# A change to a kernel

A Trainium2 kernel in raw Bass. Each change is traced through the code before it is run; then its result is given, and at the end why.

## The inputs

From the reference program:

~~~python
D_MODEL = 1024
BATCH = 1
SEQ = 1024
DEPTH = 2
N_MIXERS = 2
N_LRU_LAYERS = (DEPTH + N_MIXERS - 1) // N_MIXERS
N_ATTN_LAYERS = DEPTH // N_MIXERS
N_META = 16
GRID_W = 64
RMS_EPS = 1e-6
D_RNN = D_MODEL
LRU_BLOCKS = 8
LRU_BLOCK_W = D_RNN // LRU_BLOCKS
CONV_W = 4
CONV_PAD_LEFT = 2
LRU_C = 8.0
HEAD_DIM = 128
N_HEADS = D_MODEL // HEAD_DIM
N_KV_HEADS = 2
GQA_GROUP = N_HEADS // N_KV_HEADS
ROPE_AXIS_DIM = HEAD_DIM // 2
ROPE_PAIRS = ROPE_AXIS_DIM // 2
ROPE_THETA = 10000.0
Q_BLOCK = 128
QKV_DIM = (N_HEADS + 2 * N_KV_HEADS) * HEAD_DIM
D_FF = -(-(8 * D_MODEL) // (3 * 256)) * 256
kernel_name = "bidir_hybrid_rglru_axial_gqa_swiglu"
_drawn_inputs = setup_inputs
def setup_inputs(seed: int = 0) -> dict:
    key = jax.random.key(seed)
    ks = jax.random.split(key, 18)
    f32 = jnp.float32
    nrm = lambda k, shape, fan_in: jax.random.normal(k, shape, f32) * (fan_in ** -0.5)
    x = jax.random.normal(ks[0], (BATCH, SEQ, D_MODEL), f32)
    meta_tokens = jax.random.normal(ks[1], (N_META, D_MODEL), f32)
    norm_gains = 1.0 + 0.02 * jax.random.normal(ks[2], (DEPTH, 4, D_MODEL), f32)
    lru_w_in = nrm(ks[3], (N_LRU_LAYERS, D_MODEL, 2 * D_RNN), D_MODEL)
    lru_conv_w = nrm(ks[4], (N_LRU_LAYERS, CONV_W, D_RNN), CONV_W)
    lru_conv_b = 0.01 * jax.random.normal(ks[5], (N_LRU_LAYERS, D_RNN), f32)
    lru_gate_w = nrm(ks[6], (N_LRU_LAYERS, 2, 2, LRU_BLOCKS, LRU_BLOCK_W, LRU_BLOCK_W), LRU_BLOCK_W)
    lru_gate_b = 0.01 * jax.random.normal(ks[7], (N_LRU_LAYERS, 2, 2, D_RNN), f32)
    a_c = jax.random.uniform(ks[8], (N_LRU_LAYERS, 2, D_RNN), f32, 0.9, 0.999)
    s = a_c ** (1.0 / LRU_C)
    lru_lambda = jnp.log(s) - jnp.log1p(-s)
    lru_w_out = nrm(ks[9], (N_LRU_LAYERS, D_RNN, D_MODEL), D_RNN)
    attn_w_qkv = nrm(ks[10], (N_ATTN_LAYERS, D_MODEL, QKV_DIM), D_MODEL)
    attn_q_gain = 1.0 + 0.02 * jax.random.normal(ks[11], (N_ATTN_LAYERS, HEAD_DIM), f32)
    attn_k_gain = 1.0 + 0.02 * jax.random.normal(ks[12], (N_ATTN_LAYERS, HEAD_DIM), f32)
    attn_w_out = nrm(ks[13], (N_ATTN_LAYERS, N_HEADS * HEAD_DIM, D_MODEL), N_HEADS * HEAD_DIM)
    ffn_w_in = nrm(ks[14], (DEPTH, D_MODEL, 2 * D_FF), D_MODEL)
    ffn_w_out = nrm(ks[15], (DEPTH, D_FF, D_MODEL), D_FF)
    return {"x": x, "meta_tokens": meta_tokens, "norm_gains": norm_gains,
            "lru_w_in": lru_w_in, "lru_conv_w": lru_conv_w, "lru_conv_b": lru_conv_b,
            "lru_gate_w": lru_gate_w, "lru_gate_b": lru_gate_b, "lru_lambda": lru_lambda,
            "lru_w_out": lru_w_out, "attn_w_qkv": attn_w_qkv, "attn_q_gain": attn_q_gain,
            "attn_k_gain": attn_k_gain, "attn_w_out": attn_w_out,
            "ffn_w_in": ffn_w_in, "ffn_w_out": ffn_w_out}
def setup_inputs(seed=0):
    import zlib
    import numpy as np
    out = dict(_drawn_inputs(seed))
    spreads = {}
    factors = {'lru_gate_b': 8.0, 'attn_q_gain': 8.0, 'attn_k_gain': 8.0}
    for name, (base, spread) in spreads.items():
        noise = np.random.default_rng([zlib.crc32(name.encode()), seed]).standard_normal(out[name].shape)
        drawn = base * np.exp(spread * noise) if base else spread * noise
        out[name] = __import__('jax').numpy.asarray(drawn.astype(out[name].dtype))
    for name, factor in factors.items():
        out[name] = (out[name] * factor).astype(out[name].dtype)
    return out
~~~

## The kernel

This version passes the check below. Parts that the changes do not touch are left out, as marked.

~~~python
from contextlib import ExitStack, contextmanager
import numpy as np
import concourse.bass as bass
from concourse import mybir
ALU = mybir.AluOpType
ACT = mybir.ActivationFunctionType
AX_X = mybir.AxisListType.X
F32 = mybir.dt.float32
F32R = mybir.dt.float32r
P = 128
D_MODEL = 1024
F = D_MODEL // P
N_META, SEQ = 16, 1024
REAL = N_META + SEQ
CHUNKS = 3
CW = 348
TOKENS = CHUNKS * CW
PAD = TOKENS - REAL
# ... lines 19 to 22 left out
CONV_W, CONV_LEFT = 4, 2
HEADS, KV_HEADS = 8, 2
GROUP = HEADS // KV_HEADS
HEAD_DIM = 128
QT = 9
QW = TOKENS // QT
UNIT = 1024
WRING = 3
GAIN = 0
CONVW = GAIN + 2 * 4 * F
CONVB = CONVW + CONV_W * F
GATEB = CONVB + F
# ... lines 35 to 38 left out
U_LRU = 0
U_LRU_OUT = U_LRU + 3 * F
U_FFN0 = U_LRU_OUT + F
FFN_UNITS = 3 * FF
U_QKV = U_FFN0 + FFN_UNITS
U_ATT_OUT = U_QKV + HEADS + 2 * KV_HEADS
U_FFN1 = U_ATT_OUT + F
# ... lines 46 to 76 stand in the diff
    def after(self, name, i=0):
        return self.base + self.names.index(name) + 1 + len(self.names) * i
    def did(self, name, instruction):
        assert self.names[self.at % len(self.names)] == name, (name, self.names[self.at % len(self.names)])
        self.at += 1
        instruction.then_inc(self.sem, 1)
def trunk(nc, h0, params, rope, weights, out, spill):
    with ExitStack() as ctx:
        made = {}
        def sem(name):
            made[name] = ctx.enter_context(nc.semaphore(name))
            return made[name]
        def keep(name, shape, dt):
            return ctx.enter_context(nc.sbuf_tensor(name, shape, dt))
        @contextmanager
        def overlay():
            with ExitStack() as own:
                yield lambda name, shape, dt: own.enter_context(nc.sbuf_tensor(name, shape, dt))
        prm = keep("prm", [P, PARAMS], F32)
        ones = keep("ones", [P, P], F32)
        ident = keep("ident", [P, P], F32)
# ... lines 98 to 103 stand in the diff
        fr, rr = [], []
        for n in range(4):
            with overlay() as sb:
                fr.append(sb(f"region{n}", [P, F, TOKENS], F32))
# ... lines 108 to 120 left out
        with ExitStack() as att:
            vlo = att.enter_context(nc.sbuf_tensor("vlo", [P, QT, KV_HEADS * HEAD_DIM], F32R))
            with overlay() as sb:
                cossin = sb("cossin", [P, 2, TOKENS], F32)
                hg = sb("hg", [P, TOKENS], F32)
                hs = sb("hs", [P, TOKENS], F32)
                hsq = sb("hsq", [P, TOKENS], F32)
                hroot = sb("hroot", [P, CHUNKS, CW], F32)
# ... lines 129 to 134 stand in the diff
        banks = [ctx.enter_context(nc.psum_tensor(f"bank{s}", [P, 512], F32)) for s in range(2)]
        main_full = [sem(f"main_full{s}") for s in range(2)]
        main_free = [sem(f"main_free{s}") for s in range(2)]
        aux_full = [sem(f"aux_full{s}") for s in range(2)]
        aux_free = [sem(f"aux_free{s}") for s in range(2)]
# ... lines 140 to 147 left out
        sp_v = Steps(sem("sp_v"), [f"s{n}" for n in range(23)])
        sp_a = Steps(sem("sp_a"), ["exp"])
# ... lines 150 to 171 left out
            return (Steps(sem(f"{tag}_split_v"), ["lo"]), Steps(sem(f"{tag}_split_a"), ["hi"]),
                    Steps(sem(f"{tag}_v"), [f"sum{m}" for m in range(1, F)]),
                    Steps(sem(f"{tag}_a"), [f"copy{m}" for m in range(F)]))
        out_st = [out_steps("lo0"), out_steps("lo1")]
        def ffn_steps(tag):
            return (Steps(sem(f"{tag}_v"), ["lo_a", "lo_b"]), Steps(sem(f"{tag}_a"), ["hi_a", "hi_b"]),
                    Steps(sem(f"{tag}_sv"), [f"sum{m}" for m in range(1, F)]),
                    Steps(sem(f"{tag}_sa"), [f"sq{m}" for m in range(F)]), sem(f"{tag}_zero"))
# ... lines 180 to 182 left out
        for j in range(HN):
# ... lines 184 to 187 left out
            for jj in ([j - 1] if j else []):
                qkv_vn += [f"rec{jj}_{c}" for c in range(CHUNKS)] + [f"fin{jj}"]
                if jj >= HEADS:
                    qkv_vn += [f"dup{jj}", f"klo{jj}"]
            qkv_vn += [f"cos{j}", f"sin{j}", f"rope{j}"]
# ... lines 193 to 204 stand in the diff
        def over_f(tile):
            return tile.unsqueeze(1).broadcast_to([P, F, CW])
        def gain(layer, which, f):
            n = GAIN + (layer * 4 + which) * F + f
            return prm[:, n:n + 1]
        norms = [
            (A_T0, 0, None, 1, 2, None, (0, 0)),
            (A_T1, 3, 0, 1, 2, (0, 1), (0, 2)),
            (A_T2, 1, 0, 2, 3, (0, 3), (1, 0)),
            (A_T3, 0, 1, 2, 3, (1, 1), (1, 2)),
            (A_T4, 2, 1, None, None, (1, 3), None),
        ]
# ... lines 217 to 222 stand in the diff
            eng.dma_start(prm[:, :], params).then_inc(loaded, 16)
            for c in range(CHUNKS):
                eng.dma_start(fr[0][:, :, rows[c]], h0[:, :, rows[c]]).then_inc(loaded, 16)
            def load(n, i=None):
                slot, turn = ring(n, WRING, i, WRING)
                wait(eng, w_ready[slot], turn)
                which = n if i is None else n + i * WRING
                eng.dma_start(raw[:, slot, :], weights[which, :, :]).then_inc(raw_full[slot], 16)
# ... lines 231 to 237 left out
            t_v = t_steps[4][0]
            for c in range(CHUNKS):
                eng.wait_ge(t_v.sem, t_v.after(f"h{c}_{F - 1}"))
                eng.dma_start(out[:, :, rows[c]], fr[norms[4][1]][:, :, rows[c]]).then_inc(out_done, 16)
# ... lines 242 to 247 stand in the diff
            eng.wait_ge(const_ready, 3)
            nc.gpsimd.affine_select(out=ident[:, :], in_=ident[:, :], compare_op=ALU.not_equal, fill=1.0, base=0,
                                    pattern=[[-1, P]], channel_multiplier=1).then_inc(const_ready, 1)
            ahead = {(U_LRU + 2) % WRING: 1}
            def split(n, i=None):
                slot, turn = ring(n, WRING, i, WRING)
                first = isinstance(turn, int) and turn == 0
                wait(eng, raw_full[slot], 16 * (turn + 1))
                if not first:
                    wait(eng, w_free[slot], turn + ahead.get(slot, 0))
                eng.sem_inc(split_begun, 1)
                nc.gpsimd.tensor_scalar(whi[:, slot, :], raw[:, slot, :], 1.0, None, ALU.mult).then_inc(hi_done, 1)
                wait(eng, hi_done, n + 1 if i is None else n + i * WRING + 1)
                nc.gpsimd.tensor_tensor(wlo[:, slot, :], raw[:, slot, :], whi[:, slot, :].bitcast(F32),
                                        ALU.subtract).then_inc(w_ready[slot], 1)
            def units(a, b):
                turns = (b - a) // WRING
                if turns > 1:
                    with eng.Fori(0, turns) as i:
                        for n in range(WRING):
                            split(a + n, i)
                    a += turns * WRING
                for n in range(a, b):
                    split(n)
            def u_lo(t):
                v, a, g = t_steps[t]
                lo = rr[norms[t][4]]
                for c in range(CHUNKS):
# ... lines 276 to 283 stand in the diff
            units(at, UNITS)
        @block.tensor
        def _(eng):
            held = [(U_LRU + 2) % WRING]
            def mm(out_, lhs, rhs, start, stop):
                ins = nc.tensor.matmul(out_, lhs, rhs, start=start, stop=stop)
                return ins
            def free_held(ins):
                if held:
                    ins.then_inc(w_free[held.pop(0)], 1)
            def job(n, i, per, parts, chunk_ready=None, unit=None, unit_per=0, width=CW, after_k=None):
                slot, turn = main(n, i, per)
                wait(eng, main_free[slot], turn)
                if unit is not None:
                    for u in unit:
                        s, t = ring(u, WRING, i, unit_per)
                        wait(eng, w_ready[s], t + 1)
                for c in range(CHUNKS):
                    if chunk_ready is not None:
                        chunk_ready(c)
                    todo = parts(c)
                    for k, (sh, sl, mh, ml) in enumerate(todo):
                        if after_k is not None:
                            after_k(c, k)
                        dst = slots[slot][0:sh.shape[1], c, 0:width]
                        last = k == len(todo) - 1
                        a = mm(dst, sh, mh, k == 0, False)
                        if k == 0:
                            free_held(a)
                        b = mm(dst, sh, ml, False, False)
                        d = mm(dst, sl, mh, False, last)
                d.then_inc(main_full[slot], 1)
# ... lines 316 to 322 left out
            def norm(t):
                base, h, m, hi, lo, g1, g0 = norms[t]
                v, a, g = t_steps[t]
                if m is not None:
                    s = out_st[t // 2][2] if t in (1, 3) else ffn_st[t // 2 - 1][2]
                    eng.wait_ge(s.sem, s.after(f"sum{F - 1}"))
                    for c in range(CHUNKS):
                        b, turn = aux(base + c)
# ... lines 331 to 394 left out
            def head_sum(j):
                for c in range(CHUNKS):
                    b, turn = aux(A_QKV + j * CHUNKS + c)
# ... lines 398 to 408 left out
            for t in range(VJOBS):
                uv = [U_QKV + HN, U_QKV + HN + 1]
                def v_parts(c, t=t):
                    tok = slice((CHUNKS * t + c) * QW, (CHUNKS * t + c + 1) * QW)
                    parts = []
                    for k in range(F):
                        s = uv[k // 4] % WRING
                        col = slice((k % 4) * 256, (k % 4 + 1) * 256)
                        parts.append((rr[2][:, k, tok], rr[3][:, k, tok], whi[:, s, col], wlo[:, s, col]))
                    return parts
                job(J_QKV + HN + t, None, 0, v_parts, unit=uv, width=KV_HEADS * HEAD_DIM)
                if t == 0:
# ... lines 421 to 490 stand in the diff
            norm(4)
        @block.scalar
        def _(eng):
            act = nc.scalar.activation
            def full(n, i=None, per=0):
                s, t = main(n, i, per)
                eng.wait_ge(main_full[s], t + 1)
                return s
            def norm(t):
                base, h, m, hi, lo, g1, g0 = norms[t]
                v, a, g = t_steps[t]
                def sqrt(n, c):
                    b, turn = aux(n)
                    eng.wait_ge(aux_full[b], turn + 1)
                    act(root[:, c, :], banks[b][:, 0:CW], ACT.Sqrt, bias=eps[:, 0:1], scale=1.0 / D_MODEL).then_inc(aux_free[b], 1)
# ... lines 506 to 511 left out
                def sq(c):
# ... lines 513 to 516 left out
                    if c:
                        b, turn = aux(base + c - 1)
                        eng.wait_ge(aux_full[b], turn + 1)
                    a.did(f"sq{c}", act(squares[:, :, :], fr[h][:, :, rows[c]], ACT.Square))
                def high(c):
                    eng.wait_ge(v.sem, v.after(f"u{c}_{F - 1}"))
                    a.did(f"hi{c}", act(rr[hi][:, :, rows[c]], scaled[:, :, :], ACT.Copy))
# ... lines 524 to 541 left out
            with eng.Fori(0, F) as i:
# ... lines 543 to 545 left out
                _, t = main(J_LRU, i, 6)
                eng.wait_ge(main_free[s], t + 1)
                eng.wait_ge(v.sem, v.after("ix1", i) - len(lru_vn))
                a.did("tap0", act(xc[:, :], xpad[:, 0:TOKENS], ACT.Identity, bias=prm[:, bass.ds(i + CONVB, 1)],
                                  scale=prm[:, bass.ds(i + CONVW, 1)]))
# ... lines 551 to 555 left out
                for g in range(4):
                    s = full(J_LRU + 2 + g, i, 6)
                    act(chunked(rt[:, g, :]), slots[s][:, :, 0:CW], ACT.Sigmoid,
                        bias=prm[:, bass.ds(i + (GATEB + g * F), 1)]).then_inc(main_free[s], 1)
                for d in range(2):
                    s, t = main(J_LRU + 2 + 2 * d, i, 6)
                    eng.wait_ge(main_free[s], t + 1)
# ... lines 563 to 570 left out
                    a.did(f"root{d}", act(rt[:, 6 + d, :], rt[:, 6 + d, :], ACT.Sqrt))
            def mixer_out(layer):
                u0, j0, src, hi, lo, m, back = outs[layer]
                sv, sa, v, a = out_st[layer]
# ... lines 575 to 583 stand in the diff
                eng.wait_ge(h_spilled, 16 * (1 + 2 * layer))
                eng.dma_start(fr[back][:, :, :], spill).then_inc(h_back, 16)
                for n in range(F):
                    s = full(j0 + n)
                    a.did(f"copy{n}", act(chunked(fr[m][:, n, :]), slots[s][:, :, 0:CW], ACT.Copy))
                    if n > 1:
                        eng.wait_ge(v.sem, v.after(f"sum{n - 1}"))
                    act(chunked(sqtile[:, :] if n else sumsq[:, :]), slots[s][:, :, 0:CW], ACT.Square).then_inc(main_free[s], 1)
            def ffn(layer):
                u0, j0, hi, lo, mid, acc, back = ffns[layer]
                v, a, sv, sa, zero = ffn_st[layer]
                def silu(n, i, u_before):
                    s = full(j0 + n, i, 12)
                    if u_before is not None:
                        sb, tb = main(j0 + u_before, i, 12)
                        wait(eng, main_free[sb], tb + 1)
                    act(chunked(fr[mid][:, 4, :]), slots[s][:, :, 0:CW], ACT.Silu).then_inc(main_free[s], 1)
                def high(x, n, i):
                    s, t = main(j0 + n, i, 12)
                    eng.wait_ge(main_free[s], t + 1)
                    a.did(f"hi_{x}", act(rr[mid][:, 2 * (x == "b"), :], fr[mid][:, 5, :], ACT.Copy))
# ... lines 605 to 615 left out
                eng.dma_start(fr[back][:, :, :], spill).then_inc(h_back, 16)
                for f in range(F):
                    s, t = main(j0 + FFN_JOBS - F + f)
                    eng.wait_ge(main_free[s], t + 1)
                    if f > 1:
                        eng.wait_ge(sv.sem, sv.after(f"sum{f - 1}"))
# ... lines 622 to 625 left out
            norm(2)
            eng.wait_ge(t_steps[2][2].sem, t_steps[2][2].after("lo2"))
            eng.dma_start(cossin[:, :, :], rope).then_inc(tables_in, 16)
# ... lines 629 to 636 stand in the diff
                    eng.wait_ge(aux_full[b], turn + 1)
                    if j:
                        eng.wait_ge(v.sem, v.after(f"rec{j - 1}_{c}"))
                    act(hroot[:, c, :], banks[b][:, 0:CW], ACT.Sqrt, bias=eps[:, 0:1], scale=1.0 / HEAD_DIM).then_inc(aux_free[b], 1)
# ... lines 641 to 646 left out
            for j in range(HN):
# ... lines 648 to 656 left out
                act(chunked(hsq[:, :]), slots[s][:, :, 0:CW], ACT.Square).then_inc(main_free[s], 1)
                eng.wait_ge(a.sem, a.after(f"g{j}"))
                for q in range(4):
                    a.did(f"swap{j}_{q}", act(hs[32 * q:32 * q + 32, :], hg[32 * (q ^ 1):32 * (q ^ 1) + 32, :], ACT.Copy))
            v_high(0)
            head_roots(HN - 1)
# ... lines 663 to 708 stand in the diff
            norm(4)
        @block.vector
        def _(eng):
            vec = nc.vector
            def full(n, i=None, per=0):
                s, t = main(n, i, per)
                eng.wait_ge(main_full[s], t + 1)
                return s
# ... lines 717 to 739 left out
            def norm(t):
                base, h, m, hi, lo, g1, g0 = norms[t]
                v, a, g = t_steps[t]
                def recip(n, c, name):
                    b, turn = aux(n)
# ... lines 745 to 815 left out
                    eng.wait_ge(sa.sem, sa.after("hi", i))
                    sv.did("lo", vec.tensor_tensor(rr[lo][:, i, :], fr[src][:, i, :], rr[hi][:, i, :].bitcast(F32), ALU.subtract))
# ... lines 818 to 823 left out
            def ffn(layer):
                u0, j0, hi, lo, mid, acc, back = ffns[layer]
                v, a, sv, sa, zero = ffn_st[layer]
                vec.memset(fr[acc][:, :, :], 0.0).then_inc(zero, 1)
                def mult(n, i, split=None):
# ... lines 829 to 840 left out
                def add(n, f, i):
# ... lines 842 to 856 left out
                def square_sum(f):
                    eng.wait_ge(sa.sem, sa.after(f"sq{f}"))
                    if f > 1:
                        eng.wait_ge(sv.sem, sv.after(f"sum{f - 1}"))
# ... lines 861 to 867 left out
            norm(1)
            ffn(0)
            norm(2)
# ... lines 871 to 878 stand in the diff
            def head_norm(j):
                for c in range(CHUNKS):
                    b, turn = aux(A_QKV + j * CHUNKS + c)
# ... lines 882 to 888 stand in the diff
                if j >= HEADS:
                    eng.wait_ge(v.sem, v.after(f"fin{j}"))
                    v.did(f"dup{j}", vec.tensor_copy(kf[:, REAL:TOKENS], kf[:, 0:PAD]))
# ... lines 892 to 894 left out
            def v_low(t):
                s = full(J_QKV + HN + t)
                eng.wait_ge(a.sem, a.after(f"v{t}"))
                vec.tensor_tensor(vlo[0:QW, 3 * t:3 * t + 3, :], slots[s][0:QW, :, 0:256],
                                  vhi[0:QW, 3 * t:3 * t + 3, :].bitcast(F32), ALU.subtract).then_inc(main_free[s], 1)
            for j in range(HN):
# ... lines 901 to 904 left out
                v.did(f"sin{j}", vec.tensor_tensor(hs[:, :], hs[:, :], cossin[:, 1, :], ALU.mult))
                eng.wait_ge(v.sem, v.after(f"sin{j}"))
                v.did(f"rope{j}", vec.tensor_tensor(head_row(j), hg[:, :], hs[:, :], ALU.add))
            v_low(0)
# ... lines 909 to 963 stand in the diff
            norm(4)
def unit_of(w, c0, cols=P):
    k = w.shape[0] // P
    return w[:, c0:c0 + cols].reshape(k, P, cols).transpose(1, 0, 2).reshape(P, k * cols)
def lay_out_weights(lru_w_in, lru_gate_w, lru_w_out, attn_w_qkv, attn_w_out, ffn_w_in, ffn_w_out):
    units = []
# ... lines 970 to 973 left out
        units.append(np.concatenate([g, g], axis=1))
    units += [unit_of(lru_w_out[0], n * P) for n in range(F)]
    def ffn(layer):
# ... lines 977 to 979 left out
        got = up(0) + up(1)
# ... lines 981 to 992 left out
def rope_tables():
# ... lines 994 to 1001 left out
    for axis in range(2):
        for half in range(2):
            at = axis * 64 + half * 32
# ... lines 1005 to 1013 left out
    cols = [a["norm_gains"].reshape(8 * F, P), a["lru_conv_w"].reshape(CONV_W * F, P), a["lru_conv_b"].reshape(F, P),
            a["lru_gate_b"].reshape(4 * F, P), a["lru_lambda"].reshape(2 * F, P), a["attn_q_gain"].reshape(1, P),
            a["attn_k_gain"].reshape(1, P)]
# ... lines 1017 to 1026 left out
    got = np.asarray(r.results[0]["out_dram"])
    return np.ascontiguousarray(got.transpose(2, 1, 0).reshape(TOKENS, D_MODEL)[N_META:REAL])[None]
~~~

## The check

Each version is built for the chip and then run in the instruction-level simulator with its race detector on. The run must end, and the outputs must be finite and agree with the reference within bounds. A version can fail by a data race, a semaphore race, a deadlock, NaN or inf, wrong values, a read of memory that it has not written, or a refusal by the build. The simulator fills memory that was never written with NaN and refuses most reads of bytes that still belong to an earlier tile.

## Change 1, to the kernel above

~~~diff
--- before.py
+++ after.py
@@ -46,31 +46,40 @@
 UNITS = U_FFN1 + FFN_UNITS
 FFN_JOBS = 2 * FF + (FF // 2) * F
 VJOBS = QT // 3
-J_LRU = 0
+J_LRU = 2
 J_LRU_OUT = J_LRU + 6 * F
 J_FFN0 = J_LRU_OUT + F
 J_QKV = J_FFN0 + FFN_JOBS
 J_ATT = J_QKV + HEADS + KV_HEADS + VJOBS
 J_ATT_OUT = J_ATT + QT * HEADS
 J_FFN1 = J_ATT_OUT + F
-ATT_AUX = HEADS * 3 + KV_HEADS
 A_T0 = 0
 A_T1 = A_T0 + CHUNKS
 A_T2 = A_T1 + 2 * CHUNKS
 A_QKV = A_T2 + 2 * CHUNKS
-A_ATT = A_QKV + (HEADS + KV_HEADS) * CHUNKS
-A_T3 = A_ATT + QT * ATT_AUX
+A_T3 = A_QKV + (HEADS + KV_HEADS) * CHUNKS
 A_T4 = A_T3 + 2 * CHUNKS
+TURNED = HEADS * CHUNKS + KV_HEADS
+BEFORE = ((A_T3 + 1) // 2, A_T3 // 2)
 def ring(n, size, i=None, per=0):
     assert per % size == 0
     return n % size, n // size + (0 if i is None else i * (per // size))
 def main(n, i=None, per=0):
     return ring(n, 2, i, per)
-def aux(n, i=None, per=0):
-    return ring(n, 2, i, per)
+def aux(n):
+    bank, turn = ring(n, 2)
+    return bank, turn + (0 if n < A_T3 else QT * (KV_HEADS if bank else TURNED))
+def turned(k, i):
+    return BEFORE[0] + k + TURNED * i
+def summed(kv, i):
+    return BEFORE[1] + kv + KV_HEADS * i
 def wait(eng, sem, value):
     if not isinstance(value, int) or value > 0:
         eng.wait_ge(sem, value)
+def turned_unit(u, t):
+    return CHUNKS * u + t + (u > 1) + (u > 5)
+SUMS_AFTER = {1: CHUNKS * 2, 5: CHUNKS * 6 + 1}
+VALUES_AT = {0: ([], [], [0, 1]), 1: ([], [2], [3]), 2: ([4], [5], []), 3: ([6], [7], [8])}
 class Steps:
     def __init__(self, sem, names, base=0):
         self.sem, self.names, self.base, self.at = sem, list(names), base, 0
@@ -98,6 +107,7 @@
         eps = keep("eps", [P, 1], F32)
         sp = keep("softplus", [P, 6, 2 * F], F32)
         stat = keep("stat", [P, 2, 8], F32)
+        rsum = keep("rsum", [P, HEADS, 1], F32)
         raw = keep("raw", [P, WRING, UNIT], F32)
         whi = keep("whi", [P, WRING, UNIT], F32R)
         wlo = keep("wlo", [P, WRING, UNIT], F32R)
@@ -129,6 +139,8 @@
                 hrstd = sb("hrstd", [P, CHUNKS, CW], F32)
             with overlay() as sb:
                 prob = sb("prob", [P, 2, TOKENS], F32)
+                turn_f = sb("turn_f", [P, 2, CHUNKS, CW], F32)
+                recips = sb("recips", [P, GROUP * QW], F32)
                 qsh = sb("qsh", [P, HEADS, QW], F32R)
                 qsl = sb("qsl", [P, HEADS, QW], F32R)
         slots = [ctx.enter_context(nc.psum_tensor(f"slot{s}", [P, CHUNKS, 512], F32)) for s in range(2)]
@@ -193,12 +205,45 @@
         qkv_an += ["v0", f"khi{HN - 1}", "v1", "v2"]
         qkv_vn += [f"rec{HN - 1}_{c}" for c in range(CHUNKS)] + [f"fin{HN - 1}", f"dup{HN - 1}", f"klo{HN - 1}"]
         qkv_a, qkv_v = Steps(sem("qkv_a"), qkv_an), Steps(sem("qkv_v"), qkv_vn)
-        att_a = Steps(sem("att_a"), [f"{n}{u}" for u in range(HEADS) for n in ("e", "qh", "hi0_", "hi1_", "hi2_")], base=2)
-        att_v = Steps(sem("att_v"), [f"{n}{u}" for u in range(HEADS) for n in ("mx", "neg", "ql", "sum", "rcp", "scale")],
-                      base=7 + 6 * HEADS)
-        end_a = Steps(sem("att_end_a"), [f"{n}{u}" for u in range(HEADS) for n in ("e", "hi0_", "hi1_", "hi2_")
-                                         if n != "e" or u < HEADS - 1])
-        end_v = Steps(sem("att_end_v"), [f"{n}{u}" for u in range(HEADS - 1) for n in ("mx", "neg", "sum", "rcp", "scale")])
+        def att_steps(tag, names, last):
+            got = []
+            for u in range(HEADS):
+                for n in names:
+                    ahead = {"mx": 2, "e": 1, "sum": 1, "rcp": 1}.get(n.rstrip("_").rstrip("012") if n[0] == "e" else n, 0)
+                    if last and (n in ("qh", "ql") or u + ahead >= HEADS):
+                        continue
+                    got.append(f"{n}{u}")
+            return Steps(sem(tag), got)
+        A_NAMES = ("qh", "e0_", "e1_")
+        V_NAMES = ("hi0_", "hi1_", "ql", "mx", "hi2_", "sum", "rcp")
+        G_NAMES = ("lo0_", "lo1_", "lo2_")
+        att_a, end_a = att_steps("att_a", A_NAMES, False), att_steps("att_end_a", A_NAMES, True)
+        att_v, end_v = att_steps("att_v", V_NAMES, False), att_steps("att_end_v", V_NAMES, True)
+        att_g = att_steps("att_g", G_NAMES, False)
+        first_a = Steps(sem("att_first_a"), ["qh", "e0", "e1"])
+        first_v = Steps(sem("att_first_v"), ["ql", "pad", "mx0", "sum0", "rcp0", "mx1"])
+        def is_last(i):
+            return isinstance(i, int) and i == QT - 1
+        def max_done(k, i):
+            if isinstance(i, int) and i == 0 and k < 2:
+                return first_v.sem, first_v.after(f"mx{k}")
+            if k < 2:
+                return att_v.sem, att_v.after(f"mx{k + 6}", i - 1)
+            st = end_v if is_last(i) else att_v
+            return st.sem, st.after(f"mx{k - 2}", 0 if is_last(i) else i)
+        def recip_done(k, i):
+            if isinstance(i, int) and i == 0 and k < 1:
+                return first_v.sem, first_v.after("rcp0")
+            if k < 1:
+                return att_v.sem, att_v.after("rcp7", i - 1)
+            st = end_v if is_last(i) else att_v
+            return st.sem, st.after(f"rcp{k - 1}", 0 if is_last(i) else i)
+        def slice_done(k, i):
+            if k >= HEADS:
+                return att_v.sem, att_v.after(f"ql{k - HEADS}", i)
+            if isinstance(i, int) and i == 0:
+                return first_v.sem, first_v.after("ql")
+            return att_v.sem, att_v.after(f"ql{k}", i - 1)
         rows = [slice(c * CW, (c + 1) * CW) for c in range(CHUNKS)]
         def chunked(tile):
             return tile.rearrange("p (c w) -> p c w", c=CHUNKS)
@@ -217,6 +262,11 @@
         ffns = [(U_FFN0, J_FFN0, 1, 2, 3, 0, 1), (U_FFN1, J_FFN1, 2, 3, 0, 1, 2)]
         outs = [(U_LRU_OUT, J_LRU_OUT, 3, 1, 2, 0, 3), (U_ATT_OUT, J_ATT_OUT, 0, 2, 3, 1, 0)]
         SP_BASE = {1: 0, 2: 1, 3: 2}
+        def flat(region):
+            return region[:, :, :].rearrange("p f t -> p (f t)")
+        vhi = flat(rr[1])[:, 4 * TOKENS:4 * TOKENS + QT * 256].rearrange("p (k d) -> p k d", k=QT)
+        PT = [[flat(rr[r])[:, kv * QT * GROUP * QW:(kv + 1) * QT * GROUP * QW]
+               .rearrange("p (k h q) -> p k h q", k=QT, h=GROUP) for r in (2, 3)] for kv in range(KV_HEADS)]
         block = ctx.enter_context(nc.Block())
         @block.sync
         def _(eng):
@@ -242,6 +292,9 @@
             eng.wait_ge(out_done, 16 * CHUNKS)
         @block.gpsimd
         def _(eng):
+            for s in range(2):
+                eng.sem_inc(main_full[s], 1)
+                eng.sem_inc(main_free[s], 1)
             nc.gpsimd.memset(ones[:, :], 1.0).then_inc(const_ready, 1)
             nc.gpsimd.memset(eps[:, :], EPS).then_inc(const_ready, 1)
             nc.gpsimd.memset(ident[:, :], 0.0).then_inc(const_ready, 1)
@@ -276,8 +329,24 @@
                     eng.wait_ge(a.sem, a.after(f"hi{c}"))
                     g.did(f"lo{c}", nc.gpsimd.tensor_tensor(
                         lo[:, :, rows[c]], scaled[:, :, :], rr[norms[t][3]][:, :, rows[c]].bitcast(F32), ALU.subtract))
+            def attention_lo():
+                def tile_steps(i):
+                    for u in range(HEADS):
+                        for t in range(CHUNKS):
+                            st = end_v if is_last(i) else att_v
+                            eng.wait_ge(st.sem, st.after(f"hi{t}_{u}", 0 if is_last(i) else i))
+                            hi, lo = (PT[u // GROUP][x][0:QW, 3 * t:3 * t + 3, u % GROUP, :] for x in range(2))
+                            att_g.did(f"lo{t}_{u}", nc.gpsimd.tensor_tensor(
+                                lo, turn_f[0:QW, u % 2, t, :].rearrange("p (k q) -> p k q", k=3), hi.bitcast(F32), ALU.subtract))
+                with eng.Fori(0, QT - 1) as i:
+                    tile_steps(i)
+                tile_steps(QT - 1)
             at = 0
             for t, until in ((0, U_LRU + 3), (1, U_FFN0 + 2), (2, U_QKV + 1), (3, U_FFN1 + 2)):
+                if t == 3:
+                    units(at, U_ATT_OUT + 1)
+                    at = U_ATT_OUT + 1
+                    attention_lo()
                 units(at, until)
                 at = until
                 u_lo(t)
@@ -421,70 +490,75 @@
                     head_squares_ready(HN - 1)
                     head_sum(HN - 1)
             release(*uv)
-            KH = lambda kv: (rr[1][:, kv, :], rr[1][:, 2 + kv, :])
-            flat1 = rr[1][:, :, :].rearrange("p f t -> p (f t)")
-            vhi = flat1[:, 4 * TOKENS:4 * TOKENS + QT * 256].rearrange("p (k d) -> p k d", k=QT)
-            PT = [[rr[r][:, :, :].rearrange("p f t -> p (f t)")[:, kv * QT * GROUP * QW:(kv + 1) * QT * GROUP * QW]
-                   .rearrange("p (k h q) -> p k h q", k=QT, h=GROUP) for r in (2, 3)] for kv in range(KV_HEADS)]
-            def scores(u, i):
-                wait(eng, att_v.sem, slice_ready(u, i))
-                kh, kl = KH((u % HEADS) // GROUP)
-                job(J_ATT + u, i, HEADS, lambda c: [(qsh[:, u % HEADS, :], qsl[:, u % HEADS, :], kh[:, rows[c]], kl[:, rows[c]])])
-            def slice_ready(u, i):
-                if u < HEADS:
-                    return 1 if i is None else att_v.after(f"ql{u}", i) - len(att_v.names)
-                return att_v.after(f"ql{u - HEADS}", i)
-            def transposes(u, i):
-                if u == 0:
-                    wait(eng, att_v.sem, att_v.base + len(att_v.names) * i)
-                elif isinstance(i, int):
-                    wait(eng, end_v.sem, end_v.after(f"scale{u - 1}"))
-                else:
-                    wait(eng, att_v.sem, att_v.after(f"scale{u - 1}", i))
-                for t in range(CHUNKS):
-                    b, turn = aux(A_ATT + 3 * u + t + (u > 4), i, ATT_AUX)
-                    wait(eng, aux_free[b], turn)
-                    for k in range(3):
-                        kt = 3 * t + k
-                        ins = nc.tensor.transpose(banks[b][0:QW, k * QW:(k + 1) * QW],
-                                                  prob[0:QW, u % 2, kt * QW:(kt + 1) * QW], ident[0:QW, 0:QW])
-                    ins.then_inc(aux_full[b], 1)
-            def values(kv, i):
-                n = A_ATT + (15 if kv == 0 else 25)
-                last = A_ATT + (11 if kv == 0 else 24)
-                for d in (0, 1):
-                    b, turn = aux(last - d, i, ATT_AUX)
-                    wait(eng, aux_free[b], turn + 1)
-                b, turn = aux(n, i, ATT_AUX)
-                wait(eng, aux_free[b], turn)
-                hi, lo = PT[kv]
-                cols = slice(kv * HEAD_DIM, (kv + 1) * HEAD_DIM)
-                for kt in range(QT):
-                    dst = banks[b][:, 0:GROUP * QW]
-                    mh = hi[0:QW, kt, :, :].rearrange("p h q -> p (h q)")
-                    ml = lo[0:QW, kt, :, :].rearrange("p h q -> p (h q)")
+            def scores(k, c, i):
+                slot, turn = main(J_ATT + k, i, HEADS) if not isinstance(i, int) else main(J_ATT + k + HEADS * i)
+                if c == 0:
+                    eng.wait_ge(*slice_done(k, i))
+                    wait(eng, main_free[slot], turn)
+                u = k % HEADS
+                kv = u // GROUP
+                dst = slots[slot][0:QW, c, 0:CW]
+                kh, kl = rr[1][:, kv, rows[c]], rr[1][:, KV_HEADS + kv, rows[c]]
+                free_held(mm(dst, qsh[:, u, :], kh, True, False))
+                mm(dst, qsh[:, u, :], kl, False, False)
+                ins = mm(dst, qsl[:, u, :], kh, False, True)
+                if c == CHUNKS - 1:
+                    ins.then_inc(main_full[slot], 1)
+            def transposes(u, t, i):
+                if t == 0:
+                    slot, turn = main(J_ATT + u, i, HEADS) if not isinstance(i, int) else main(J_ATT + u + HEADS * i)
+                    eng.wait_ge(main_free[slot], turn + 1)
+                turn = turned(turned_unit(u, t), i)
+                eng.wait_ge(aux_free[0], turn)
+                for k in range(3):
+                    kt = 3 * t + k
+                    ins = nc.tensor.transpose(banks[0][0:QW, k * QW:(k + 1) * QW],
+                                              prob[0:QW, u % 2, kt * QW:(kt + 1) * QW], ident[0:QW, 0:QW])
+                ins.then_inc(aux_full[0], 1)
+            def sums(kv, k, i, of):
+                eng.wait_ge(aux_free[0], turned(k, i))
+                for h in range(GROUP):
+                    eng.wait_ge(*recip_done(kv * GROUP + h, of))
+                    ins = nc.tensor.transpose(banks[0][:, h * QW:(h + 1) * QW],
+                                              rsum[0:QW, kv * GROUP + h, :].broadcast_to([QW, P]), ident[0:QW, 0:QW])
+                ins.then_inc(aux_full[0], 1)
+            def values(kv, kts, i):
+                for kt in kts:
+                    if kt == 0:
+                        eng.wait_ge(aux_free[1], summed(kv, i))
+                    eng.wait_ge(att_g.sem, att_g.after(f"lo{kt // 3}_{(kv + 1) * GROUP - 1}", i))
+                    dst = banks[1][:, 0:GROUP * QW]
+                    cols = slice(kv * HEAD_DIM, (kv + 1) * HEAD_DIM)
+                    mh, ml = (PT[kv][x][0:QW, kt, :, :].rearrange("p h q -> p (h q)") for x in range(2))
                     mm(dst, vhi[0:QW, kt, cols], mh, kt == 0, False)
                     mm(dst, vhi[0:QW, kt, cols], ml, False, False)
                     ins = mm(dst, vlo[0:QW, kt, cols], mh, False, kt == QT - 1)
-                ins.then_inc(aux_full[b], 1)
-            def tile_steps(i, ahead):
+                    if kt == QT - 1:
+                        ins.then_inc(aux_full[1], 1)
+            def tile_steps(i, first=False, last=False):
                 for u in range(HEADS):
-                    if u + 2 < HEADS or ahead:
-                        scores(u + 2, i)
-                    transposes(u, i)
-                    if u == 4:
-                        values(0, i)
-                values(1, i)
+                    kv, of = (0, i) if u >= GROUP else (1, i - 1)
+                    for t in range(CHUNKS):
+                        if u + 2 < HEADS or not last:
+                            scores(u + 2, t, i)
+                        transposes(u, t, i)
+                        if of is not i and first:
+                            continue
+                        values(kv, VALUES_AT[u % GROUP][t], of)
+                    if u in SUMS_AFTER and not (first and u == 1):
+                        sums(kv, SUMS_AFTER[u], i, of)
             eng.wait_ge(qkv_v.sem, qkv_v.after(f"klo{HN - 1}"))
             for u in range(2):
-                eng.wait_ge(att_v.sem, 1)
-                kh, kl = KH(0)
-                job(J_ATT + u, None, 0, lambda c: [(qsh[:, u, :], qsl[:, u, :], kh[:, rows[c]], kl[:, rows[c]])])
+                for c in range(CHUNKS):
+                    scores(u, c, 0)
             s, t = main(J_QKV + HN + VJOBS - 1)
             eng.wait_ge(main_free[s], t + 1)
-            with eng.Fori(0, QT - 1) as i:
-                tile_steps(i, True)
-            tile_steps(QT - 1, False)
+            tile_steps(0, first=True)
+            with eng.Fori(1, QT - 1) as i:
+                tile_steps(i)
+            tile_steps(QT - 1, last=True)
+            values(1, range(QT), QT - 1)
+            sums(1, TURNED, QT - 1, QT - 1)
             mixer_out(1)
             norm(3)
             ffn(1, 3)
@@ -575,9 +649,7 @@
                 if layer == 0:
                     eng.wait_ge(lru_v.sem, lru_v.after("z", F - 1))
                 else:
-                    for n in (15, 25):
-                        b, turn = aux(A_ATT + n + (QT - 1) * ATT_AUX)
-                        eng.wait_ge(aux_free[b], turn + 1)
+                    eng.wait_ge(aux_free[1], summed(1, QT - 1) + 1)
                 with eng.Fori(0, F) as i:
                     sa.did("hi", act(rr[hi][:, i, :], fr[src][:, i, :], ACT.Copy))
                 eng.wait_ge(sv.sem, F)
@@ -629,8 +701,6 @@
             eng.wait_ge(h_spilled, 16 * 3)
             a, v = qkv_a, qkv_v
             kf = fr[1][:, :, :].rearrange("p f t -> p (f t)")[:, 4 * TOKENS + QT * 256:5 * TOKENS + QT * 256]
-            flat1 = rr[1][:, :, :].rearrange("p f t -> p (f t)")
-            vhi = flat1[:, 4 * TOKENS:4 * TOKENS + QT * 256].rearrange("p (k d) -> p k d", k=QT)
             def head_roots(j):
                 for c in range(CHUNKS):
                     b, turn = aux(A_QKV + j * CHUNKS + c)
@@ -663,46 +733,50 @@
             k_high(HN - 1)
             v_high(1)
             v_high(2)
-            a, v = att_a, att_v
-            eng.wait_ge(qkv_v.sem, qkv_v.after(f"fin{HEADS - 1}"))
             eng.wait_ge(qkv_v.sem, qkv_v.after(f"klo{HN - 1}"))
-            act(qsh[:, :, :], fr[0][:, :, 0:QW], ACT.Copy).then_inc(a.sem, 1)
-            PT = [[rr[r][:, :, :].rearrange("p f t -> p (f t)")[:, kv * QT * GROUP * QW:(kv + 1) * QT * GROUP * QW]
-                   .rearrange("p (k h q) -> p k h q", k=QT, h=GROUP) for r in (2, 3)] for kv in range(KV_HEADS)]
-            def exps(u, i, neg, mark):
-                s, _ = main(J_ATT + u, i, HEADS)
-                b = u % 2
-                eng.wait_ge(*neg)
-                mark(act(chunked2(prob, b), slots[s][0:QW, 0:2, 0:CW], ACT.Exp, bias=stat[0:QW, b, 1:2],
-                         accum_out=stat[0:QW, b, 2:3]))
-                act(prob[0:QW, b, 2 * CW:REAL], slots[s][0:QW, 2, 0:CW - PAD], ACT.Exp, bias=stat[0:QW, b, 1:2],
-                    accum_out=stat[0:QW, b, 3:4]).then_inc(main_free[s], 1)
-            def chunked2(tile, b):
-                return tile[0:QW, b, 0:2 * CW].rearrange("p (c w) -> p c w", c=2)
-            def out_rows(kv, n, i):
-                b, turn = aux(A_ATT + n, i, ATT_AUX)
-                eng.wait_ge(aux_full[b], turn + 1)
-                dst = fr[0][:, kv * GROUP:(kv + 1) * GROUP, bass.ds(i * QW, QW)]
-                act(dst, banks[b][:, 0:GROUP * QW].rearrange("p (h q) -> p h q", h=GROUP), ACT.Copy).then_inc(aux_free[b], 1)
-            def tile_steps(i, ahead):
-                a, v, turn_ = (att_a, att_v, i) if ahead else (end_a, end_v, 0)
+            first_a.did("qh", act(qsh[:, :, :], fr[0][:, :, 0:QW], ACT.Copy))
+            def exp(k, c, i, did):
+                slot, _ = main(J_ATT + k, i, HEADS) if not isinstance(i, int) else main(J_ATT + k + HEADS * i)
+                b = k % 2
+                w = CW if c < CHUNKS - 1 else CW - PAD
+                if c == 0:
+                    eng.wait_ge(*max_done(k, i))
+                ins = act(prob[0:QW, b, c * CW:c * CW + w], slots[slot][0:QW, c, 0:w], ACT.Exp, bias=stat[0:QW, b, 0:1],
+                          scale=-1.0, accum_out=stat[0:QW, b, 1 + c:2 + c])
+                if c == CHUNKS - 1:
+                    ins.then_inc(main_free[slot], 1)
+                else:
+                    did(ins)
+            def tile_steps(i, first=False, last=False):
+                a = end_a if last else att_a
                 for u in range(HEADS):
-                    if u + 1 < HEADS or ahead:
-                        exps(u + 1, i, (v.sem, v.after(f"neg{u}", turn_)), lambda x, u=u: a.did(f"e{u}", x))
-                    if ahead:
+                    if not last:
                         a.did(f"qh{u}", act(qsh[:, u, :], fr[0][:, u, bass.ds(i * QW + QW, QW)], ACT.Copy))
-                    if u == 5:
-                        out_rows(0, 15, i)
                     for t in range(CHUNKS):
-                        b, turn = aux(A_ATT + 3 * u + t + (u > 4), i, ATT_AUX)
-                        eng.wait_ge(aux_full[b], turn + 1)
-                        a.did(f"hi{t}_{u}", act(PT[u // GROUP][0][0:QW, 3 * t:3 * t + 3, u % GROUP, :],
-                                                banks[b][0:QW, 0:CW].rearrange("p (k q) -> p k q", k=3), ACT.Copy))
-                out_rows(1, 25, i)
-            exps(0, None, (v.sem, len(v.names) + 4), lambda x: x.then_inc(a.sem, 1))
-            with eng.Fori(0, QT - 1) as i:
-                tile_steps(i, True)
-            tile_steps(QT - 1, False)
+                        if u + 1 < HEADS or not last:
+                            exp(u + 1, t, i, lambda ins: a.did(f"e{t}_{u}", ins))
+                        turn = turned(turned_unit(u, t), i)
+                        eng.wait_ge(aux_full[0], turn + 1)
+                        if t == 0 and not (first and u < 2):
+                            eng.wait_ge(att_g.sem, att_g.after(f"lo2_{(u - 2) % HEADS}", i if u >= 2 else i - 1))
+                        act(turn_f[0:QW, u % 2, t, :], banks[0][0:QW, 0:CW], ACT.Copy).then_inc(aux_free[0], 1)
+                    if u in SUMS_AFTER and not (first and u == 1):
+                        sums(SUMS_AFTER[u], i, u == 5 and first)
+            def sums(k, i, none_before):
+                eng.wait_ge(aux_full[0], turned(k, i) + 1)
+                if not none_before:
+                    kv, of = (1, i - 1) if k == SUMS_AFTER[5] else (0, i - 1)
+                    if k == TURNED:
+                        kv, of = 0, i
+                    eng.wait_ge(aux_free[1], summed(kv, of) + 1)
+                act(recips[:, :], banks[0][:, 0:GROUP * QW], ACT.Copy).then_inc(aux_free[0], 1)
+            for c in range(CHUNKS):
+                exp(0, c, 0, lambda ins: first_a.did(f"e{c}", ins))
+            tile_steps(0, first=True)
+            with eng.Fori(1, QT - 1) as i:
+                tile_steps(i)
+            tile_steps(QT - 1, last=True)
+            sums(TURNED, QT - 1, False)
             mixer_out(1)
             norm(3)
             ffn(1)
@@ -871,8 +945,6 @@
             a, v = qkv_a, qkv_v
             eng.wait_ge(tables_in, 16)
             eng.wait_ge(h_spilled, 16 * 3)
-            flat1 = rr[1][:, :, :].rearrange("p f t -> p (f t)")
-            vhi = flat1[:, 4 * TOKENS:4 * TOKENS + QT * 256].rearrange("p (k d) -> p k d", k=QT)
             kf = fr[1][:, :, :].rearrange("p f t -> p (f t)")[:, 4 * TOKENS + QT * 256:5 * TOKENS + QT * 256]
             def head_row(j):
                 return fr[0][:, j, :] if j < HEADS else kf
@@ -882,7 +954,7 @@
                     eng.wait_ge(aux_free[b], turn + 1)
                     v.did(f"rec{j}_{c}", vec.reciprocal(hrstd[:, c, :], hroot[:, c, :]))
                 eng.wait_ge(v.sem, v.after(f"rec{j}_{CHUNKS - 1}"))
-                scale = HEAD_DIM ** -0.5 if j < HEADS else 1.0
+                scale = -HEAD_DIM ** -0.5 if j < HEADS else 1.0
                 row = head_row(j)
                 v.did(f"fin{j}", vec.scalar_tensor_tensor(out=chunked(row), in0=chunked(row), scalar=scale, in1=hrstd[:, :, :],
                                                           op0=ALU.mult, op1=ALU.mult))
@@ -909,55 +981,60 @@
             head_norm(HN - 1)
             v_low(1)
             v_low(2)
-            a, v = att_a, att_v
-            PT = [[rr[r][:, :, :].rearrange("p f t -> p (f t)")[:, kv * QT * GROUP * QW:(kv + 1) * QT * GROUP * QW]
-                   .rearrange("p (k h q) -> p k h q", k=QT, h=GROUP) for r in (2, 3)] for kv in range(KV_HEADS)]
-            eng.wait_ge(a.sem, 1)
-            vec.tensor_tensor(qsl[:, :, :], fr[0][:, :, 0:QW], qsh[:, :, :].bitcast(F32), ALU.subtract).then_inc(v.sem, 1)
-            vec.memset(prob[:, :, REAL:TOKENS], 0.0).then_inc(v.sem, 1 + len(v.names))
-            def row_max(u, i, mark1, wait1, mark2, sem=v.sem):
-                s = full(J_ATT + u, i, HEADS)
-                b = u % 2
-                mark1(vec.tensor_reduce(stat[0:QW, b, 0:1], slots[s][0:QW, :, 0:CW], mybir.AxisListType.XY, ALU.max))
-                eng.wait_ge(sem, wait1)
-                mark2(vec.tensor_scalar(stat[0:QW, b, 1:2], stat[0:QW, b, 0:1], -1.0, None, ALU.mult))
-            def normalise(u, i, marks, waits, sem=v.sem):
-                s, t = main(J_ATT + u, i, HEADS)
-                b = u % 2
-                eng.wait_ge(main_free[s], t + 1)
-                marks[0](vec.tensor_tensor(stat[0:QW, b, 4:5], stat[0:QW, b, 2:3], stat[0:QW, b, 3:4], ALU.add))
-                eng.wait_ge(sem, waits[0])
-                marks[1](vec.reciprocal(stat[0:QW, b, 5:6], stat[0:QW, b, 4:5]))
-                eng.wait_ge(sem, waits[1])
-                marks[2](vec.tensor_scalar(prob[0:QW, b, 0:REAL], prob[0:QW, b, 0:REAL], stat[0:QW, b, 5:6], None, ALU.mult))
-            inc = lambda x: x.then_inc(v.sem, 1)
-            ahead_of = len(v.names)
-            row_max(0, None, inc, ahead_of + 3, inc)
-            normalise(0, None, (inc, inc, inc), (ahead_of + 5, ahead_of + 6))
-            def tile_steps(i, ahead):
-                a, v, turn_ = (att_a, att_v, i) if ahead else (end_a, end_v, 0)
+            eng.wait_ge(first_a.sem, 1)
+            first_v.did("ql", vec.tensor_tensor(qsl[:, :, :], fr[0][:, :, 0:QW], qsh[:, :, :].bitcast(F32), ALU.subtract))
+            first_v.did("pad", vec.memset(prob[:, :, REAL:TOKENS], 0.0))
+            def row_max(k, i, did):
+                slot, turn = main(J_ATT + k, i, HEADS) if not isinstance(i, int) else main(J_ATT + k + HEADS * i)
+                eng.wait_ge(main_full[slot], turn + 1)
+                if not (isinstance(i, int) and i == 0 and k < 2):
+                    eng.wait_ge(main_free[slot], turn)
+                did(vec.tensor_reduce(stat[0:QW, k % 2, 0:1], slots[slot][0:QW, :, 0:CW], mybir.AxisListType.XY, ALU.min))
+            def row_sum(k, i, st, names, turn_):
+                slot, turn = main(J_ATT + k, i, HEADS) if not isinstance(i, int) else main(J_ATT + k + HEADS * i)
+                b = k % 2
+                eng.wait_ge(main_free[slot], turn + 1)
+                st.did(names[0], vec.tensor_reduce(stat[0:QW, b, 4:5], stat[0:QW, b, 1:4], AX_X, ALU.add))
+                eng.wait_ge(st.sem, st.after(names[0], turn_))
+                st.did(names[1], vec.reciprocal(rsum[0:QW, k % HEADS, :], stat[0:QW, b, 4:5]))
+            def outputs(kv, of):
+                eng.wait_ge(aux_full[1], summed(kv, of) + 1)
+                k, i = (SUMS_AFTER[5], of) if kv == 0 else (SUMS_AFTER[1], of + 1) if not is_last(of) else (TURNED, of)
+                eng.wait_ge(aux_free[0], turned(k, i) + 1)
+                dst = fr[0][:, kv * GROUP:(kv + 1) * GROUP, bass.ds(of * QW, QW)]
+                vec.tensor_tensor(dst, banks[1][:, 0:GROUP * QW].rearrange("p (h q) -> p h q", h=GROUP),
+                                  recips[:, :].rearrange("p (h q) -> p h q", h=GROUP), ALU.mult).then_inc(aux_free[1], 1)
+            def tile_steps(i, first=False, last=False):
+                st, turn_ = (end_v, 0) if last else (att_v, i)
                 for u in range(HEADS):
-                    more = u + 1 < HEADS or ahead
-                    if more:
-                        row_max(u + 1, i, lambda x: v.did(f"mx{u}", x), v.after(f"mx{u}", turn_),
-                                lambda x: v.did(f"neg{u}", x), v.sem)
-                    if ahead:
-                        eng.wait_ge(a.sem, a.after(f"qh{u}", i))
-                        v.did(f"ql{u}", vec.tensor_tensor(qsl[:, u, :], fr[0][:, u, bass.ds(i * QW + QW, QW)],
-                                                          qsh[:, u, :].bitcast(F32), ALU.subtract))
-                    if more:
-                        normalise(u + 1, i, [lambda x, n=n: v.did(f"{n}{u}", x) for n in ("sum", "rcp", "scale")],
-                                  (v.after(f"sum{u}", turn_), v.after(f"rcp{u}", turn_)), v.sem)
-                    for t in range(CHUNKS):
-                        b, turn = aux(A_ATT + 3 * u + t + (u > 4), i, ATT_AUX)
-                        eng.wait_ge(a.sem, a.after(f"hi{t}_{u}", turn_))
-                        src = banks[b][0:QW, 0:CW].rearrange("p (k q) -> p k q", k=3)
-                        vec.tensor_tensor(PT[u // GROUP][1][0:QW, 3 * t:3 * t + 3, u % GROUP, :], src,
-                                          PT[u // GROUP][0][0:QW, 3 * t:3 * t + 3, u % GROUP, :].bitcast(F32),
-                                          ALU.subtract).then_inc(aux_free[b], 1)
-            with eng.Fori(0, QT - 1) as i:
-                tile_steps(i, True)
-            tile_steps(QT - 1, False)
+                    if u == 0 and not first:
+                        outputs(0, i - 1)
+                    if u == GROUP and not first:
+                        outputs(1, i - 1)
+                    def high(t):
+                        eng.wait_ge(aux_free[0], turned(turned_unit(u, t), i) + 1)
+                        st.did(f"hi{t}_{u}", vec.tensor_copy(PT[u // GROUP][0][0:QW, 3 * t:3 * t + 3, u % GROUP, :],
+                                                             turn_f[0:QW, u % 2, t, :].rearrange("p (k q) -> p k q", k=3)))
+                    high(0)
+                    high(1)
+                    if not last:
+                        eng.wait_ge(att_a.sem, att_a.after(f"qh{u}", i))
+                        st.did(f"ql{u}", vec.tensor_tensor(qsl[:, u, :], fr[0][:, u, bass.ds(i * QW + QW, QW)],
+                                                           qsh[:, u, :].bitcast(F32), ALU.subtract))
+                    if u + 2 < HEADS or not last:
+                        row_max(u + 2, i, lambda ins: st.did(f"mx{u}", ins))
+                    high(2)
+                    if u + 1 < HEADS or not last:
+                        row_sum(u + 1, i, st, (f"sum{u}", f"rcp{u}"), turn_)
+            row_max(0, 0, lambda ins: first_v.did("mx0", ins))
+            row_sum(0, 0, first_v, ("sum0", "rcp0"), 0)
+            row_max(1, 0, lambda ins: first_v.did("mx1", ins))
+            tile_steps(0, first=True)
+            with eng.Fori(1, QT - 1) as i:
+                tile_steps(i)
+            tile_steps(QT - 1, last=True)
+            outputs(0, QT - 1)
+            outputs(1, QT - 1)
             mixer_out(1)
             norm(3)
             ffn(1)
~~~

### Trace

1. The diff in order.
   - Constants: `J_LRU` 0 to 2. `A_T3` becomes `A_QKV + 30`. `TURNED`, `BEFORE`, an offset in `aux`, `turned`, `summed`, `turned_unit`, `SUMS_AFTER` and `VALUES_AT` are new.
   - Tiles: `rsum` kept; `turn_f` and `recips` in the attention overlay.
   - Steps: `att_steps`, `att_g`, `first_a`, `first_v`, and the helpers `max_done`, `recip_done`, `slice_done`. `vhi` and `PT` move to shared code.
   - gpsimd: one `sem_inc` on each `main_full` and `main_free`; `attention_lo` writes the low half of `PT`.
   - tensor: bank 0 carries turned probabilities and sums, bank 1 carries values; tile 0 is peeled.
   - scalar: `mixer_out` waits on bank 1; exp uses scale -1; bank 0 is copied to `turn_f` or `recips`.
   - vector: queries get a negative scale, row max becomes min, `outputs` multiplies by `recips`.

2. Main slots. Job 2 has slot 0, turn 1, and waits `main_free[0]` >= 1. The gpsimd `sem_inc` gives that, and the order is `main_full[s]` first, then `main_free[s]`, so the full count already holds its extra 1 when the tensor engine starts. A reader waits `t + 1` = 2: the extra 1 plus the job's own increment. Both slots start consistently.

3. Auxiliary counts before attention. `A_T1` = 3, `A_T2` = 9, `A_QKV` = 15, `A_T3` = 45. Jobs 0 to 44 put 23 on bank 0 and 22 on bank 1, which is `BEFORE` = (23, 22).

4. Space. First overlay: `cossin` 8352, three rows 12528, `hroot` and `hrstd` 8352, total 29232 bytes. Second: `prob` 8352, `turn_f` 8352, `recips` 1856, `qsh` and `qsl` 7424, total 25984. The overlay's maximum does not grow; only `rsum` adds 32 bytes. Other tiles lie in left-out lines, so no full total can be formed.

5. Names against `did`. Vector's loop body issues hi0_, hi1_, ql, mx, hi2_, sum, rcp, which is `V_NAMES`. Scalar issues qh, e0_, e1_. In the last tile mx exists for u < 6, sum and rcp for u < 7, e for u < 7, and no qh or ql; the `last` filter with ahead 2, 1 and 1 drops the same ones. The assertion holds.

6. Opening of attention. `first_a` qh (1) leads vector to ql (1), pad (2), mx0 (3). `exp(0, 0, 0)` waits `first_v` mx0, so the pad columns precede the first transposes, which wait `main_free` of job 0. Vector's `row_sum(0)` waits the same free. Could `qsh[:, 0, :]` be overwritten by qh0 while scores(0) reads it? Scalar has by then waited mx0, and vector issued that only after `main_full`. Ordered.

7. Buffer reuse in the first units. Does `exp(2, ...)` overwrite `prob[:, 0]` too soon? Scalar has waited for all three fulls of unit 0 first. Does it overwrite `stat[:, 0, 1:4]` before `row_sum(0)` reads it? It waits mx0 of `att_v`, issued after rcp0, and rcp0 itself follows a wait on sum0. Does `turn_f[:, 0]` lose unit 0? Unit 2 waits `lo2_0` of `att_g`, and gpsimd waits vector's hi before reading. All closed.

8. Legality of new operands. Gpsimd reads `turn_f` and `PT`, both SBUF. Vector's `outputs` has one PSUM input, `banks[1]`, and one SBUF input, `recips`. The Trainium skill's PSUM page allows at most one tensor input from PSUM for VectorE and bars GpSimd from PSUM; both are kept.

9. Bank 0 indices within a tile. `turned_unit(u, t) = 3u + t + (u > 1) + (u > 5)`: units 0 and 1 give 0 to 5; a sum takes 6; units 2 to 5 give 7 to 18; a sum takes 19; units 6 and 7 give 20 to 25. That is 26 = `TURNED`.

10. Tile 0 on tensor, with `first=True`. The guard is `if u in SUMS_AFTER and not (first and u == 1)`, so index 6 is not issued. Is a count lowered anywhere for it? `turned(k, i)` returns `BEFORE[0] + k + TURNED * i` with no correction.
   - k = 0: waits `aux_free[0]` >= 23; 23 have been given.
   - k = 5: waits 28; 23 + 5 = 28.
   - after k = 5 is copied out by scalar: 29.
   - k = 7, `transposes(2, 0, 0)`: `turned(7, 0)` = 30, so the wait is >= 30.

11. Can anything bring `aux_free[0]` from 29 to 30? In attention it is raised only by scalar's copy to `turn_f` and by scalar's `sums`. Scalar uses the same guard, `not (first and u == 1)`, so its sum at 6 is absent too. Scalar's next copy, unit 2 chunk 0, needs `aux_full[0]` >= `turned(7, 0) + 1` = 31 while only 29 fulls have been given, and tensor is stopped before giving another. Vector raises only `aux_free[1]`. The new gpsimd `sem_inc` lines touch only the main semaphores.

12. Might an uneven count be hidden in left-out lines before attention? Those lines are outside the diff, and the earlier version started attention at `A_ATT` = 45 under the plain ring count, needing exactly one increment per job.
   The later count agrees: real jobs on bank 0 are 25 + 8 * 26 + 1 (final sum) = 234, and `aux(46)` gives 23 + 9 * 26 = 257 = 23 + 234. The final sum itself uses `turned(26, 8)` = 23 + 26 + 208 = 257, the very index `norm(3)` then takes for its first bank 0 job. So `aux` fits the skipped job, and `turned` is one too high from k = 7 of tile 0 on.

13. A middle trip, i = 4, k = 0: `turned` = 127; jobs really before it are 23 + 25 + 78 = 126. The excess never heals, so it is not confined to tile 0.

14. The other engines at the stop. Vector runs the highs of unit 1, then for unit 2 waits `aux_free[0]` >= 31. Gpsimd waits for `hi0_2`. Sync waits for later units. Tensor has issued scores(4) chunk 0 and stands on 30. No engine can move another.

15. Bank 1. `summed(0, 0)` = 22, so the first values job waits 22 frees, the exact number; and `aux(45)` gives 22 + 18 = 40 after 18 value jobs. That numbering is sound, but is not reached.

16. Weighing. No race or refusal was found ahead of unit 2 of tile 0, and names, space and operands raise nothing. The unmet wait `aux_free[0]` >= 30 against 29 increments is certain on every schedule. The forecast is a hang in the first attention tile.

Verdict before the run: it deadlocks (chance of passing: 3 in 100).

### Result

The version deadlocked.

~~~text
DeadlockException: Deadlock detected!
simulate(): machine quiescent with 39 timeline(s) still parked — deadlock:
  core 0 I-322: parked on SemWait { wait: SyncWait { sync_type: semaphore, id: 164, ant_name: Some("att_v"), wait_mode: sem_ge_reg, wait_value: None, wait_reg: Some("Pool_tmp_319") }, receive_overhead_ns: 35 }
  core 0 I-3532: parked on SemWait { wait: SyncWait { sync_type: semaphore, id: 106, ant_name: Some("aux_free0"), wait_mode: sem_ge_imm, wait_value: Some(30), wait_reg: None }, receive_overhead_ns: 29 }
~~~

## Trying a fix

Steps 10 to 12 found this: `aux_free0` parked at 30 is `turned(7, 0)`, against 29 increments. The `att_v` line is Pool waiting behind it; only two of 39 timelines are printed. `turned` must leave out tile 0's unissued index 6; `aux` and `summed` already count correctly.

~~~diff
--- before.py
+++ after.py
@@ -71,5 +71,6 @@
     return bank, turn + (0 if n < A_T3 else QT * (KV_HEADS if bank else TURNED))
 def turned(k, i):
-    return BEFORE[0] + k + TURNED * i
+    skipped = 0 if isinstance(i, int) and i == 0 and k <= SUMS_AFTER[1] else 1
+    return BEFORE[0] + k - skipped + TURNED * i
 def summed(kv, i):
     return BEFORE[1] + kv + KV_HEADS * i
~~~

Index 7 of tile 0 now waits 29, tile 1 starts at 48, and the last sum waits 256, leaving 257 for `aux(46)`. All three engines share the helper, and the attention loop's `i`, over `Fori(1, QT - 1)`, is not an int, so there it always subtracts one. Bank 1's hand-over, the reuse of `recips` and `rsum`, and the tail have not yet run; recounting them shows no stop, but a hidden race or refusal remains possible. Chance of passing: 82 in 100.

The patched version passed the check.

The pass confirms the new count and that no second fault stood behind it in the simulator; the patched version was not run on a chip. The patch cures the fault: each of the tensor engine's bank 0 waits in attention now equals the jobs issued before it, and each wait through `turned` on scalar and vector is for one more. It adds no order and gives up nothing of the change. Dropping the guard so that index 6 is issued in tile 0 would not do by itself: it would read `rsum` of heads 4 to 7, which is not yet written there, and `aux` would need one more bank 0 turn.

## Why change 1 failed

The rule, from the Trainium skill's page on debugging hangs, is that an unsatisfiable semaphore wait hangs the kernel, so a chip would be expected to hang too. Before the change, attention took its bank 0 counts from `aux`, one turn for each job in every tile, and no first tile was peeled, so index and count could not part. Not run on a chip.

The trace in hindsight. The trace's forecast was right. Steps 10 and 11 decided it: a wait for 30 against 29 frees, with scalar's sum skipped by the same guard. Recounted: 25 jobs in tile 0, 26 in each of eight later tiles and one final sum make 234, and 23 + 234 = 257; at i = 4 the wait was 127 against 126 earlier jobs. Step 12 had to infer the count of 23 past left-out lines; the printed value 30 confirms the wait, and the pass with 29 shows that 29 frees arrive. The patched version changes only `turned`, so its pass settles the main-slot offset, names, space and bank 1 numbering in the simulator.

To carry over. When a loop's first trip is peeled and skips a job on a counted bank, recount the formula that turns job indices into semaphore values, from the first index after the skipped one to the hand-over after the loop.
